# A change to a kernel

A Trainium2 kernel in raw Bass. Each change is traced through the code before it is run; then its result is given, and at the end why.

## The inputs

From the reference program:

~~~python
D_MODEL = 1024
BATCH = 1
SEQ = 256
DEPTH = 2
N_HEADS = 16
N_KV_GROUPS = 2
HEADS_PER_GROUP = N_HEADS // N_KV_GROUPS
HEAD_DIM = 64
N_KV_PARTS = 6
N_BRANCH = 3
L_CMP = 32
STRIDE_CMP = 16
L_SLC = 64
N_SEL = 16
WINDOW = 512
Q_CHUNK = 64
CONV_WIDTH = 31
FFN_HIDDEN = -(-(8 * D_MODEL) // (3 * 256)) * 256
EPS = 1e-6
NEG = -1e30
FORCE = 1e9
DEPTH_2 = 1
N_MEM = 256
D_MIX = D_MODEL
ML_HEADS = 4
ML_DH = D_MIX // 2 // ML_HEADS
ML_W = ML_HEADS * ML_DH
ML_CHUNK = 64
CONV_W = 4
FX_HEADS = 8
FX_DH = (D_MIX - ML_W) // FX_HEADS
FX_W = FX_HEADS * FX_DH
Q_BLOCK = 128
X_HEADS = 4
X_DH = D_MODEL // X_HEADS
D_FF = 4 * D_MODEL
IN_SIZES = (2 * ML_W, ML_W, ML_W, ML_HEADS, ML_HEADS, FX_W, FX_W, FX_W, FX_HEADS)
IN_COLS = 4 * ML_W + 2 * ML_HEADS + 3 * FX_W + FX_HEADS
_drawn_inputs = setup_inputs
def setup_inputs(seed=0):
    out = dict(first_inputs(seed))
    for name, value in second_inputs(seed + 1).items():
        if name != "x":
            out[name + "_2"] = value
    return out
def setup_inputs(seed=0):
    import zlib
    import numpy as np
    out = dict(_drawn_inputs(seed))
    spreads = {}
    factors = {'a_ln_b': 3.12,
     'cmp_pos_k': 8.0,
     'b_norm': 4.921,
     'ml_conv_b_2': 8.0,
     'ml_b_i_2': 64.0,
     'ml_b_f_2': 34.936,
     'fx_b_f_2': 26.168,
     'ln_x_2': 5.077,
     'ln_mem_2': 3.583}
    for name, (base, spread) in spreads.items():
        noise = np.random.default_rng([zlib.crc32(name.encode()), seed]).standard_normal(out[name].shape)
        drawn = base * np.exp(spread * noise) if base else spread * noise
        out[name] = __import__('jax').numpy.asarray(drawn.astype(out[name].dtype))
    for name, factor in factors.items():
        out[name] = (out[name] * factor).astype(out[name].dtype)
    return out
~~~

## The kernel

This version passes the check below. Parts that the changes do not touch are left out, as marked.

~~~python
from contextlib import ExitStack
import concourse.bass as bass
from concourse import mybir
F32 = mybir.dt.float32
F32R = mybir.dt.float32r
ACT = mybir.ActivationFunctionType
ALU = mybir.AluOpType
AX = mybir.AxisListType
P = 128
S, D = 256, 1024
TT = S // P
KT = D // P
# ... lines 13 to 19 left out
NCMP = 15
# ... lines 21 to 23 left out
D_FF = 4 * D
# ... lines 25 to 27 left out
XSCALE = (D // XH) ** -0.5
# ... lines 29 to 34 left out
def build_kernel(nc, a, out):
# ... lines 36 to 41 left out
    with ctx:
# ... lines 43 to 46 left out
        def sem(name):
            return ctx.enter_context(nc.semaphore(name))
        raw = [sb(f"raw{i}", [P, SLOT]) for i in range(RAWS)]
        split_slot = [halves(f"split{i}", [P, SLOT]) for i in range(SPLITS)]
        h = sb("h", [P, TT, D])
        scaled = sb("scaled", [P, TT, D])
# ... lines 53 to 55 left out
        actf = act[:, :]
# ... lines 57 to 62 left out
        gain_row = sb("gain_row", [P, D])
# ... lines 64 to 66 left out
        mean_w = sb("mean_w", [P, P])
# ... lines 68 to 74 left out
        nhalf = sb("nhalf", [P, 8])
        eps_col = sb("eps_col", [P, 1])
        posT = sb("posT", [P, 2, 32])
        soft = sb("soft", [P, 3, 800])
        softf = soft[:, :, :].rearrange("p a b -> p (a b)")
# ... lines 80 to 98 left out
        bank = [ctx.enter_context(nc.psum_tensor(f"bank{i}", [P, 512], F32)) for i in range(8)]
# ... lines 100 to 104 left out
        taps = vf[0:TAPS + TAPS2, 0:D]
# ... lines 106 to 111 left out
        diag = actf[:, 0:NDIAG * TAPG * P].rearrange("p (g t c) -> p g t c", t=TAPG, c=P)
        window = ptf[:, 0:2 * 32 * 2 * NCMP].rearrange("p (b l g n) -> p b l g n", b=2, l=32, g=GROUPS)
        BIAS = 416
        biases = actf[:, 0:HEADS * BIAS].rearrange("p (h c) -> p h c", c=BIAS)
        k2 = vf[:, 0:1024].rearrange("p (g b k) -> p g b k", g=GROUPS, b=2)
        vtok = vf[:, 1024:1536].rearrange("p (t b c) -> p t b c", t=TT, b=2)
        memk = actf[:, 0:2048].rearrange("p (f m) -> p f m", m=S)
        memv = actf[:, 2048:4096].rearrange("p (t c) -> p t c", t=TT)
        MLV = MLD + 1
        mlv = actf[:, 4096:4096 + TT * MLH * MLV].rearrange("p (t h c) -> p t h c", t=TT, c=MLV)
        mlo = actf[:, 5136:6160].rearrange("p (t c) -> p t c", t=TT)
        fxv = actf[:, 6160:7184].rearrange("p (t c) -> p t c", t=TT)
        row = scaled[0:FXH, :, :].rearrange("p a b -> p (a b)").rearrange("p (r t) -> p r t", t=S)
        memraw = actf[:, 0:2048].rearrange("p (t n) -> p t n", t=TT)
# ... lines 126 to 129 left out
                      slice(272, 287), slice(288, 544), slice(544, 800)]
        raw_loaded = [sem(f"raw_loaded{i}") for i in range(RAWS)]
        split_hi = sem("split_hi")
        split_lo = sem("split_lo")
        slots_used = sem("slots_used")
        x_loaded = [sem("x_loaded0"), sem("x_loaded1")]
        vecs_loaded = sem("vecs_loaded")
        taps_loaded = sem("taps_loaded")
        vecs_loaded_pool = sem("vecs_loaded_pool")
        vecs_loaded_sp = sem("vecs_loaded_sp")
        small_loaded = sem("small_loaded")
        mem_loaded = sem("mem_loaded")
        gains_loaded = sem("gains_loaded")
        last_gain_loaded = sem("last_gain_loaded")
        xn_hi = sem("xn_hi")
        ffa_hi = sem("ffa_hi")
        ffa_ready = sem("ffa_ready")
        conv_link = sem("conv_link")
        conv_dve = sem("conv_dve")
        silu_hi = sem("silu_hi")
        silu_lo = sem("silu_lo")
        o_hi = sem("o_hi")
        gates_copied = sem("gates_copied")
        out_stored = sem("out_stored")
        pool_step = sem("pool_step")
        consts_built = sem("consts_built")
        bias_built = sem("bias_built")
        h_ready = sem("h_ready")
        ss_ready = sem("ss_ready")
        ms_ready = sem("ms_ready")
        rstd_ready = sem("rstd_ready")
        root_diag_ready = sem("root_diag_ready")
        turned = sem("turned")
        xn_ready = sem("xn_ready")
        acc_done = sem("acc_done")
        out_ready = sem("out_ready")
        pre_turned = sem("pre_turned")
        pre_copied = sem("pre_copied")
        up_done = sem("up_done")
        gate_act = sem("gate_act")
        glu_done = sem("glu_done")
        diag_built = sem("diag_built")
        diag_used = sem("diag_used")
        conv_out = sem("conv_out")
# ... lines 174 to 182 stand in the diff
        kv_done = sem("kv_done")
        window_zero = sem("window_zero")
        window_ready = sem("window_ready")
        kv_dve = sem("kv_dve")
        kv_act = sem("kv_act")
        phi_done = sem("phi_done")
        q_done = sem("q_done")
        q_ready = sem("q_ready")
        score_done = sem("score_done")
        shifted = sem("shifted")
        exp_done = sem("exp_done")
        dve_link = sem("dve_link")
        act_link = sem("act_link")
        inverse_ready = sem("inverse_ready")
        coef_ready = sem("coef_ready")
        weighed = sem("weighed")
        p_turned = sem("p_turned")
        pt_dve = sem("pt_dve")
        pt_act = sem("pt_act")
        pv_done = sem("pv_done")
        o_ready = sem("o_ready")
        in2_done = sem("in2_done")
        in2_act = sem("in2_act")
        in2_dve = sem("in2_dve")
        conv4_done = sem("conv4_done")
        qk_ready = sem("qk_ready")
        rows_done = sem("rows_done")
        cols_turned = sem("cols_turned")
        xkv_done = sem("xkv_done")
        xkv_act = sem("xkv_act")
        ml_score = sem("ml_score")
        ml_shift = sem("ml_shift")
        ml_exp = sem("ml_exp")
        ml_weight = sem("ml_weight")
        ml_num = sem("ml_num")
        ml_copied = sem("ml_copied")
        ml_sq = sem("ml_sq")
        ml_ms = sem("ml_ms")
        ml_rstd = sem("ml_rstd")
        ml_out = sem("ml_out")
        ml_turned = sem("ml_turned")
        ml_ready = sem("ml_ready")
        chunks, chunk_of, freed, is_split, used_cols = [], {}, [], [], []
        def chunk(stage, parts, by=None, to_split=True, cols=SLOT):
# ... lines 227 to 245 left out
        def tall(stage, w, k, acc, tiles):
            chunk(stage, [(lambda s: kn(s, D, 2), by_rows(w)[:, k:k + 2, :])],
# ... lines 248 to 252 left out
        for c in range(KT):
            pair("pw1", a["a_pw1_w"][0], P * c, D + P * c, (up_done, c + 1))
# ... lines 255 to 271 left out
        wide("gates", a["b_w_in"][0], D, 48, (q_done, 1))
# ... lines 273 to 290 left out
        for c in range(2):
            half_rows("xkv_v", a["w_xkv_2"][0], D + 512 * c, (xkv_done, 4 + 2 * c + 2))
# ... lines 293 to 370 left out
                sp.wait_ge(out_ready, t + 1)
                sp.dma_start(out[0].rearrange("(t p) n -> p t n", p=P)[:, t, :],
                             scaled[:, t, :]).then_inc(out_stored, 16)
            sp.wait_ge(out_stored, 32)
        @block.gpsimd
        def _(pool):
            nc.gpsimd.memset(ident[:, :], 0.0).then_inc(pool_step, 1)
            nc.gpsimd.memset(nhalf[:, :], -0.5).then_inc(pool_step, 1)
            nc.gpsimd.memset(eps_col[:, :], EPS).then_inc(pool_step, 1)
            pool.wait_ge(pool_step, 3)
            nc.gpsimd.affine_select(out=ident[:, :], in_=ident[:, :], compare_op=ALU.not_equal, fill=1.0,
                                    base=0, pattern=[[-1, P]], channel_multiplier=1).then_inc(consts_built, 1)
            for dst, src in pool_loads:
                pool.dma_start(dst, src).then_inc(vecs_loaded_pool, 16)
            def root(k):
                for t in range(TT):
                    c = TT * k + t
                    pool.wait_ge(ss_ready, c + 1)
                    nc.gpsimd.tensor_scalar(msq[:, c:c + 1], ssq[:, c:c + 1], EPS, None,
                                            ALU.add).then_inc(ms_ready, 1)
                    pool.wait_ge(ms_ready, c + 1)
                    nc.gpsimd.tensor_tensor(rstd[:, c:c + 1], msq[:, c:c + 1], nhalf[:, 0:1],
                                            ALU.pow).then_inc(rstd_ready, 1)
            root(CONV)
            nc.gpsimd.memset(mean_w[:, :], 1.0 / D).then_inc(pool_step, 1)
            nc.gpsimd.memset(causal[:, :], 0.0).then_inc(pool_step, 1)
            nc.gpsimd.memset(causalT[:, :], 0.0).then_inc(pool_step, 1)
            nc.gpsimd.memset(valid[:, :], 1.0).then_inc(pool_step, 1)
            nc.gpsimd.memset(ones[:, :], 1.0).then_inc(pool_step, 1)
            nc.gpsimd.iota(dist8[:, 0:P], pattern=[[8, P]], base=0, channel_multiplier=-8,
                           allow_small_or_imprecise_dtypes=True).then_inc(pool_step, 1)
            nc.gpsimd.iota(dist8[:, P:3 * P], pattern=[[8, 2 * P]], base=-8 * P, channel_multiplier=-8,
                           allow_small_or_imprecise_dtypes=True).then_inc(pool_step, 1)
            nc.gpsimd.iota(dist8c[:, :, :], pattern=[[-8 * P, 2], [128, 16]], base=8 * 31,
                           channel_multiplier=-8, allow_small_or_imprecise_dtypes=True).then_inc(pool_step, 1)
            pool.wait_ge(pool_step, 11)
            def mask(m, pattern, base, step):
                nc.gpsimd.affine_select(out=m, in_=m, compare_op=ALU.is_ge, fill=NEG, base=base,
                                        pattern=pattern, channel_multiplier=step).then_inc(consts_built, 1)
            for m in (dist8, causal):
                mask(m[:, 0:P], [[-1, P]], 0, 1)
                mask(m[:, P:3 * P], [[-1, 2 * P]], P, 1)
            mask(dist8c[:, :, :], [[P, 2], [-16, 16]], -31, 1)
            mask(causalT[:, 0:2 * P], [[1, 2 * P]], 0, -1)
            mask(causalT[:, 2 * P:3 * P], [[1, P]], 0, -1)
            nc.gpsimd.affine_select(out=valid[:, :], in_=valid[:, :], compare_op=ALU.is_ge, fill=0.0,
                                    base=-31, pattern=[[0, 1]], channel_multiplier=1).then_inc(consts_built, 1)
            root(FFN0)
            pool.wait_ge(h_ready, h_count(FFN0, 1))
            pool.wait_ge(consts_built, 9)
            for i in range(HEADS):
                slope = 2.0 ** (-8.0 * (i + 1) / HEADS)
                nc.gpsimd.tensor_scalar(biases[:, i, 0:3 * P], dist8[:, :], slope, None, ALU.mult)
                nc.gpsimd.tensor_scalar(biases[:, i, 3 * P:3 * P + 32],
                                        dist8c[:, :, :].rearrange("p a b -> p (a b)"), slope, None,
                                        ALU.mult).then_inc(bias_built, 1)
            pool.wait_ge(h_ready, h_count(NSA, 0))
            nc.gpsimd.memset(ptf[:, 0:2 * 32 * 2 * NCMP], 0.0).then_inc(window_zero, 1)
            for k in (NSA, FFN1, MID, IN2, MEM):
                root(k)
            pool.wait_ge(ml_sq, 1)
            nc.gpsimd.tensor_scalar(den[:, 4, :], den[:, 3, :], 1.0 / MLD, EPS, ALU.mult,
                                    ALU.add).then_inc(ml_ms, 1)
            pool.wait_ge(ml_ms, 1)
            nc.gpsimd.tensor_tensor(den[:, 5, :], den[:, 4, :], nhalf[:, :], ALU.pow).then_inc(ml_rstd, 1)
            for k in (CROSS, FF, LAST):
                root(k)
        @block.scalar
        def _(sc):
            for dst, src in act_loads:
                sc.dma_start(dst, src).then_inc(vecs_loaded, 16)
            def split(c, m):
                sc.wait_ge(raw_loaded[c % RAWS], loads_through(c))
                if m >= SPLITS:
                    sc.wait_ge(*freed[of_split[m - SPLITS]])
                n = used_cols[c]
                nc.scalar.activation(split_slot[m % SPLITS][0][:, 0:n], raw[c % RAWS][:, 0:n],
                                     ACT.Copy).then_inc(split_hi, 1)
            through = splitter(split)
            def squares(k, src, ready, together=False):
                idx = turning.index(k) if k in turning else None
                def diagonal(t):
                    if idx:
                        sc.wait_ge(turned, 4 * idx)
                    sc.wait_ge(rstd_ready, TT * k + t + 1)
                    nc.scalar.activation(root_diag[:, t, :], ident[:, :], ACT.Copy,
                                         scale=rstd[:, TT * k + t:TT * k + t + 1]).then_inc(root_diag_ready, 1)
                for t in range(TT):
                    ready(t)
                    nc.scalar.activation(scaled[:, t, :], src[:, t, :], ACT.Square, scale=D ** -0.5,
                                         accum_out=ssq[:, TT * k + t:TT * k + t + 1]).then_inc(ss_ready, 1)
                    if idx is not None and not together:
                        diagonal(t)
                for t in range(TT if together else 0):
# ... lines 465 to 482 left out
            squares(CONV, h, lambda t: sc.wait_ge(x_loaded[t], 16), together=True)
            through(0)
            sc.wait_ge(pre_copied, 1)
            take_hi(CONV)
            def diagonals(g):
                ft, js = groups[g]
                if g >= NDIAG:
                    sc.wait_ge(diag_used, g - NDIAG + 1)
                for q, j in enumerate(js):
                    x = nc.scalar.activation(diag[:, g % NDIAG, q, :], ident[:, :], ACT.Copy,
                                             scale=tapT[:, ft, j:j + 1])
                x.then_inc(diag_built, 1)
            for ft in range(KT):
                through(chunk_of["pw1"][ft] + 2)
                sc.wait_ge(up_done, ft + 1)
                if ft >= 4:
                    sc.wait_ge(glu_done, ft - 3)
                nc.scalar.activation(softf[:, S * (ft % 4):S * (ft % 4) + S], bank[ft % 4][:, S:2 * S], ACT.Sigmoid,
                                     bias=vecT[:, col["a_pw1_b"] + 8 + ft:col["a_pw1_b"] + 9 + ft]
                                     ).then_inc(gate_act, 1)
                if ft == 0:
                    sc.wait_ge(pre_copied, 3)
                if ft < NDIAG:
                    diagonals(ft)
            through(chunk_of["pw2"][2])
            for b, name in enumerate(("phi_k_w2", "phi_v_w2")):
                sc.dma_start(phi2[:, b, :], a[name]).then_inc(small_loaded, 16)
            sc.dma_start(pw2_row, a["a_pw2_b"]).then_inc(small_loaded, 16)
            sc.wait_ge(pads_zero, 1)
            for b, (name, m) in enumerate((("fx_b_f_2", FXH), ("ml_b_f_2", MLH), ("ml_b_i_2", MLH))):
                sc.dma_start(gate_bias[0:m, b:b + 1], a[name].rearrange("a n -> n a")).then_inc(small_loaded, 16)
            sc.dma_start(gain_ml[:, :], a["ml_norm_2"].broadcast_to([P, MLH * MLD])).then_inc(gains_loaded, 16)
            built = NDIAG
            for ft in range(CONV_DVE, KT):
                used = max(g for g in range(len(groups)) if groups[g][0] == ft) + 1
                while built < min(used + NDIAG, len(groups)):
                    diagonals(built)
                    built += 1
                if ft != SHARED:
                    sc.wait_ge(diag_used, used)
                    nc.scalar.activation(v[:, ft, :], bank[ft][:, 0:S], ACT.Identity,
                                         bias=vecT[:, col["a_dw_b"] + ft:col["a_dw_b"] + ft + 1]
                                         ).then_inc(conv_out, 1)
            for j in range(2):
# ... lines 527 to 534 stand in the diff
                                     bias=vecT[:, col["a_ln_b"] + ft:col["a_ln_b"] + ft + 1],
                                     scale=vecT[:, col["a_ln_g"] + ft:col["a_ln_g"] + ft + 1]
                                     ).then_inc(silu_ready, 1)
            def ffn_act(which):
                stage = f"ffn{which}"
                for ft in range(FT):
                    through(chunk_of[stage + "_in"][ft] + 2)
                    n, b = UP0[stage] + ft, slice(S * (ft % 4), S * (ft % 4) + S)
                    sc.wait_ge(up_done, n + 1)
                    nc.scalar.activation(softf[:, b], bank[ft % 4][:, 0:S], ACT.Silu).then_inc(gate_act, 1)
                    sc.wait_ge(glu_done, n + 1)
                    if ft >= 4:
                        sc.wait_ge(*freed[chunk_of[stage + "_out"][ft // 2 - 2]])
                    nc.scalar.activation(ffa[0][:, ft % 4, :], ptf[:, b], ACT.Copy).then_inc(ffa_hi, 1)
            h_squares(FFN0)
            take_hi(FFN0)
            ffn_act(0)
            h_squares(NSA)
            take_hi(NSA)
            def nsa_exp(i):
                s = scores_of(i)
                sc.wait_ge(shifted, i + 1)
                for n, piece in enumerate(NSA_PIECES):
                    x = nc.scalar.activation(s[:, piece], s[:, piece], ACT.Exp, scale=-1.0,
                                             bias=nmax[:, i % 2, n:n + 1], accum_out=rsum[:, i % 2, n:n + 1])
                x.then_inc(exp_done, 1)
            sc.wait_ge(kv_done, 3)
            take_hi(NSA, 1)
            through(chunk_of["q"][0])
            for half in range(2):
                nc.scalar.activation(k2[DH * half:DH * half + DH, 1, :, :].rearrange("p b k -> p (b k)"),
                                     bank[5][DH:P, :], ACT.Copy).then_inc(kv_act, 1)
            through(chunk_of["q"][1])
            sc.wait_ge(phi_done, 2)
            nc.scalar.activation(hid[:, :, :].rearrange("p b n -> p (b n)"), bank[7][0:DH, 0:4 * NCMP],
                                 ACT.Silu).then_inc(kv_act, 1)
            sc.wait_ge(q_done, 1)
            nc.scalar.activation(gates[:, :, :].rearrange("p t c -> p (t c)"), bank[4][:, 0:96],
                                 ACT.Sigmoid).then_inc(q_ready, 1)
            for b in range(4):
                through(min(chunk_of["q"][b] + 2, chunk_of["q"][3] + 1))
                if b == 3:
                    nsa_exp(0)
                sc.wait_ge(q_done, b + 2)
# ... lines 579 to 609 left out
            sc.dma_start(gain_row[:, :], a["final_norm"].rearrange("(a n) -> a n", a=1)
                         .broadcast_to([P, D])).then_inc(gains_loaded, 16)
# ... lines 612 to 616 left out
            sc.dma_start(gain_row[:, :], a["ln_f_2"].rearrange("(a n) -> a n", a=1)
                         .broadcast_to([P, D])).then_inc(last_gain_loaded, 16)
# ... lines 619 to 657 left out
            def mlstm_exp(i):
                sc.wait_ge(ml_shift, i + 1)
                w = soft[:, i % 2, :]
                nc.scalar.activation(w[:, 0:S], w[:, 0:S], ACT.Exp, bias=rcol[:, 0, i:i + 1])
                nc.scalar.activation(w[:, S:3 * P], w[:, S:3 * P], ACT.Exp,
                                     bias=rcol[:, 1, i:i + 1]).then_inc(ml_exp, 1)
# ... lines 664 to 672 left out
            def fx_exp(i):
                n, s = HEADS + i, soft[:, i % 3, :]
                sc.wait_ge(shifted, n + 1)
                nc.scalar.activation(s[:, 0:P], s[:, 0:P], ACT.Exp, scale=-1.0, bias=nmax[:, i % 2, 0:1],
                                     accum_out=rsum[:, i % 2, 0:1])
                nc.scalar.activation(s[:, P:3 * P], s[:, P:3 * P], ACT.Exp, scale=-1.0,
                                     bias=nmax[:, i % 2, 1:2],
# ... lines 680 to 707 left out
            def x_exp(i):
                n = HEADS + FXH + i
                sc.wait_ge(shifted, n + 1)
                for t in range(TT):
                    x = nc.scalar.activation(soft[:, i % 2, S * t:S * t + S], bank[4 + i % 2][:, S * t:S * t + S],
                                             ACT.Exp, scale=XSCALE, bias=nmax[:, i % 2, 2 + t:3 + t],
# ... lines 714 to 739 left out
            for g in range(D_FF // S):
# ... lines 741 to 743 left out
                nc.scalar.activation(softf[:, 512 * (g % 3):512 * (g % 3) + 512], bank[g % 4][:, :],
# ... lines 745 to 752 left out
        def _(ve):
            links = [0]
            def link(x):
                links[0] += 1
                x.then_inc(dve_link, 1)
                ve.wait_ge(dve_link, links[0])
# ... lines 759 to 776 left out
            def add(k):
                last = last_before(k)
                through(last + 1)
                for n, (t, c) in enumerate(ends(k)):
# ... lines 781 to 784 left out
                    x = nc.vector.tensor_tensor(part, part, bank[4 + 2 * t + c][:, :], ALU.add)
# ... lines 786 to 794 left out
            def glu_pw1(ft):
# ... lines 796 to 798 left out
                nc.vector.scalar_tensor_tensor(
                    out=u[:, ft, PAD:PAD + S], in0=bank[ft % 4][:, 0:S], scalar=vecT[:, b:b + 1],
                    in1=softf[:, S * (ft % 4):S * (ft % 4) + S], op0=ALU.add, op1=ALU.mult).then_inc(glu_done, 1)
            glu_pw1(0)
            ve.wait_ge(pre_turned, 2)
            nc.vector.tensor_copy(tapT[:, :, :].rearrange("p k c -> p (k c)"),
                                  bank[5][:, 0:KT * (TAPS + TAPS2)]).then_inc(pre_copied, 1)
            ve.wait_ge(pre_turned, 3)
            nc.vector.tensor_copy(posT[:, :, :].rearrange("p b l -> p (b l)"), bank[6][:, 0:64]).then_inc(pre_copied, 1)
            glu_pw1(1)
            ve.wait_ge(pre_copied, 3)
            tasks = [lambda ft=ft: glu_pw1(ft) for ft in range(2, KT)]
            tasks += [lambda j=j: through(chunk_of["pw2"][j]) for j in range(3)]
            ve.wait_ge(glu_done, 2)
            taps_done, tap_done = 0, {}
            for fts in ((0, 1), (2, 3, SHARED)):
                for j in range(TAPS):
                    if j % 4 == 3 and tasks:
                        tasks.pop(0)()
                    if SHARED in fts and j == SHARED_TAPS:
                        fts = fts[:-1]
                    for f, ft in enumerate(fts):
                        tap, dst, src = tapT[:, ft, j:j + 1], v[:, ft, :], u[:, ft, j:j + S]
                        b = col["a_dw_b"] + ft
                        if j == 0:
                            ve.wait_ge(glu_done, ft + 1)
                            x = nc.vector.tensor_scalar(dst, src, tap, vecT[:, b:b + 1], ALU.mult, ALU.add)
                        else:
                            ve.wait_ge(conv_link, tap_done[ft])
                            x = nc.vector.scalar_tensor_tensor(out=dst, in0=src, scalar=tap, in1=dst,
                                                               op0=ALU.mult, op1=ALU.add)
                        if j == TAPS - 1:
                            x.then_inc(conv_dve, 1)
                        else:
                            taps_done += 1
                            tap_done[ft] = taps_done
                            x.then_inc(conv_link, 1)
            ve.wait_ge(diag_used, 1 + max(g for g in range(len(groups)) if groups[g][0] == SHARED))
            ve.wait_ge(conv_link, tap_done[SHARED])
            nc.vector.tensor_tensor(v[:, SHARED, :], v[:, SHARED, :], bank[SHARED][:, 0:S],
                                    ALU.add).then_inc(conv_dve, 1)
            for task in tasks:
                task()
            ve.wait_ge(stat_done, 1)
            for j in range(2):
# ... lines 844 to 861 stand in the diff
                                        ALU.mult).then_inc(normed, 1)
            def silu_halves(g):
                ve.wait_ge(silu_ready, 2 * g + 2)
                part = (slice(None), slice(2 * g, 2 * g + 2))
                nc.vector.tensor_copy(xn[0][part], v[part]).then_inc(silu_hi, 1)
                ve.wait_ge(silu_hi, g + 1)
                less_hi(xn[1][part], v[part], xn[0][part]).then_inc(silu_lo, 1)
            normalise(0)
            normalise(1)
            for g in range(4):
                silu_halves(g)
                if g + 2 < 4:
                    normalise(g + 2)
            def norm(k):
                add(k)
                take(k)
                through(last_before(k) + 3)
            def glu(which):
                stage = f"ffn{which}"
                for ft in range(FT):
                    through(chunk_of[stage + "_in"][ft] + 2)
                    n, b = UP0[stage] + ft, slice(S * (ft % 4), S * (ft % 4) + S)
                    ve.wait_ge(gate_act, n + 1)
                    nc.vector.tensor_tensor(ptf[:, b], bank[ft % 4][:, S:2 * S], softf[:, b],
                                            ALU.mult).then_inc(glu_done, 1)
                    ve.wait_ge(ffa_hi, FT * which + ft + 1)
                    less_hi(ffa[1][:, ft % 4, :], ptf[:, b], ffa[0][:, ft % 4, :]).then_inc(ffa_ready, 1)
            norm(FFN0)
            glu(0)
            norm(NSA)
            ve.wait_ge(kv_done, 1)
            ve.wait_ge(window_zero, 1)
            for b in range(2):
                kv = bank[4][:, S * b:S * b + S].rearrange("p (n l) -> p l n", l=16)
                for part in range(2):
                    ls = slice(16 * part, 16 * part + 16)
                    for g in range(GROUPS):
                        half = slice(DH * g, DH * g + DH)
                        nc.vector.tensor_tensor(window[half, b, ls, g, :], kv[half, :, part:part + NCMP],
                                                posT[half, b, ls].unsqueeze(2).broadcast_to([DH, 16, NCMP]),
                                                ALU.add).then_inc(window_ready, 1)
            ve.wait_ge(kv_done, 3)
            take(NSA, 1)
# ... lines 905 to 914 left out
            link(nc.vector.tensor_scalar(gates[:, 0, 0:HEADS], gates[:, 0, 0:HEADS], valid[:, 0:1], None, ALU.mult))
            gate_of = gates[:, :, :].rearrange("p t (b h) -> p t b h", b=3)
            through(chunk_of["q"][3] + 1)
            def nsa_shift(i):
# ... lines 919 to 922 left out
                for n, piece in enumerate(NSA_PIECES):
                    t, branch = n // 3, n % 3
                    if branch == 0:
                        src, bias = bank[i % 2][:, piece], biases[:, i, 3 * P + 16 * t:3 * P + 16 * t + NCMP]
                    elif t == 0:
                        src, bias = bank[i % 2][:, piece], biases[:, i, 0:P]
                    else:
                        src, bias = bank[2 + i % 2][:, S * (branch - 1):S * branch], biases[:, i, P:3 * P]
                    x = nc.vector.tensor_tensor_reduce(out=scores_of(i)[:, piece], in0=src, in1=bias,
                                                       scale=-DH ** -0.5, scalar=3e38, op0=ALU.add, op1=ALU.min,
                                                       accum_out=nmax[:, i % 2, n:n + 1])
                x.then_inc(shifted, 1)
            def nsa_inverse(i):
                ve.wait_ge(exp_done, i + 1)
                nc.vector.reciprocal(rcol[:, 0, 0:6], rsum[:, i % 2, :]).then_inc(inverse_ready, 1)
# ... lines 938 to 981 left out
            add(MID)
# ... lines 983 to 991 left out
            for group in range(2):
                through(chunk_of["ml_qk"][2 * group + 1] + 2)
                ve.wait_ge(in2_act, 2 * group + 2)
                for j in range(TAPS2):
                    for f in range(4):
# ... lines 997 to 999 left out
                        if j == 0:
                            b = col["ml_conv_b_2"] + ft
                            x = nc.vector.tensor_scalar(v[:, ft, :], src, tap, vecT[:, b:b + 1], ALU.mult, ALU.add)
                        else:
                            ve.wait_ge(dve_link, before + 12 * group + 4 * (j - 1) + f + 1)
                            x = nc.vector.scalar_tensor_tensor(out=v[:, ft, :], in0=src, scalar=tap, in1=v[:, ft, :],
                                                               op0=ALU.mult, op1=ALU.add)
# ... lines 1007 to 1029 left out
            for b in range(2):
                x = nc.vector.tensor_scalar(row[:, b, :], bank[6][0:FXH, S * b:S * b + S], gate_bias[:, b:b + 1],
                                            None, ALU.add)
            link(x)
# ... lines 1034 to 1037 left out
            nc.vector.tensor_scalar(row[:, 4:6, :], row[:, 2:4, :], 1.0, None, ALU.add).then_inc(rows_done, 1)
            ve.wait_ge(act_link, 2)
            link(nc.vector.scalar_tensor_tensor(out=row[:, 4:6, :], in0=row[:, 4:6, :], scalar=1.0,
                                                in1=row[:, 2:4, :], op0=ALU.subtract, op1=ALU.subtract))
            link(nc.vector.tensor_tensor(row[:, 6:8, :], row[:, 6:8, :], row[:, 4:6, :], ALU.subtract))
            link(nc.vector.scalar_tensor_tensor(out=row[:, 2:4, :], in0=row[:, 0:2, :], scalar=0.0,
                                                in1=row[:, 6:8, :], op0=ALU.min, op1=ALU.subtract))
            one = ones[0:FXH, 0:1].broadcast_to([FXH, S])
            for b in range(2):
                x = nc.vector.tensor_tensor_scan(row[:, 4 + b, :], one, row[:, 2 + b, :], 0.0, ALU.mult, ALU.add)
            link(x)
            nc.vector.tensor_scalar(row[:, 0, :], row[:, 4, :], -float(DH) ** 0.5, None, ALU.mult)
            link(nc.vector.scalar_tensor_tensor(out=row[:, 1, :], in0=bank[7][0:FXH, 0:S], scalar=gate_bias[:, 2:3],
                                                in1=row[:, 5, :], op0=ALU.add, op1=ALU.subtract))
            link(nc.vector.tensor_tensor_scan(row[:, 6, :], one, row[:, 1, :], 0.0, ALU.mult, ALU.max))
# ... lines 1053 to 1059 left out
            def ml_shifted(i):
# ... lines 1061 to 1063 left out
                nc.vector.tensor_tensor(w[:, 0:S], m[:, 0:S], causalT[:, 0:S], ALU.add)
                nc.vector.tensor_tensor(w[:, S:3 * P], m[:, P:S], causalT[:, S:3 * P], ALU.add).then_inc(ml_shift, 1)
# ... lines 1066 to 1091 left out
            link(nc.vector.scalar_tensor_tensor(out=den[:, 0, :], in0=d, scalar=-1.0, in1=d, op0=ALU.mult, op1=ALU.max))
            link(nc.vector.tensor_tensor(den[:, 1, :].rearrange("p (t h) -> p t h", t=TT),
                                         den[:, 0, :].rearrange("p (t h) -> p t h", t=TT),
                                         expm[:, :, 0:MLH], ALU.max))
            link(nc.vector.reciprocal(den[:, 2, :], den[:, 1, :]))
            nc.vector.tensor_tensor(num[:, :, 0:MLD], num[:, :, 0:MLD],
                                    den[:, 2, :].unsqueeze(2).broadcast_to([P, 8, MLD]), ALU.mult
                                    ).then_inc(ml_copied, 1)
            def fx_shift(i):
# ... lines 1101 to 1105 left out
                nc.vector.tensor_tensor_reduce(out=s[:, 0:P], in0=b[:, 0:P], in1=causal[:, 0:P],
                                               scale=-DH ** -0.5, scalar=3e38, op0=ALU.add, op1=ALU.min,
                                               accum_out=nmax[:, i % 2, 0:1])
                nc.vector.tensor_tensor_reduce(out=s[:, P:3 * P], in0=b[:, P:3 * P], in1=causal[:, P:3 * P],
                                               scale=-DH ** -0.5, scalar=3e38, op0=ALU.add, op1=ALU.min,
                                               accum_out=nmax[:, i % 2, 1:2]).then_inc(shifted, 1)
            def row_weigh(n, i, pieces, buffer):
                ve.wait_ge(exp_done, n + 1)
                link(nc.vector.reciprocal(coef[:, i % 2, 0:2], rsum[:, i % 2, 0:2]))
# ... lines 1115 to 1125 left out
            for i in range(FXH):
# ... lines 1127 to 1132 left out
                if i == 1:
                    ve.wait_ge(act_link, 4)
                    nc.vector.tensor_reduce(den[:, 3, :], mlsq, AX.X, ALU.add).then_inc(ml_sq, 1)
                if i == 4:
                    ve.wait_ge(ml_rstd, 1)
                    link(nc.vector.tensor_tensor(num[:, :, 0:MLD], num[:, :, 0:MLD],
                                                 den[:, 5, :].unsqueeze(2).broadcast_to([P, 8, MLD]), ALU.mult))
# ... lines 1140 to 1150 left out
            def x_shift(i):
                ve.wait_ge(score_done, HEADS + FXH + i + 1)
                link(nc.vector.tensor_reduce(nmax[:, i % 2, 0:2], bank[4 + i % 2][:, :]
# ... lines 1154 to 1174 left out
            for g in range(D_FF // S):
# ... lines 1176 to 1178 left out
                nc.vector.scalar_tensor_tensor(out=ptf[:, b], in0=bank[g % 4][:, :], scalar=0.0,
                                               in1=softf[:, 512 * (g % 3):512 * (g % 3) + 512],
# ... lines 1181 to 1185 left out
            add(LAST)
# ... lines 1187 to 1193 left out
        def _(te):
            mm = nc.tensor.matmul
# ... lines 1196 to 1207 left out
            def mm3(dst, left, right, start, stop):
                mm(dst, left[0], right[0], start=start, stop=False)
                mm(dst, left[0], right[1], start=False, stop=False)
                return mm(dst, left[1], right[0], start=False, stop=stop)
# ... lines 1212 to 1214 left out
            def turn(k, src=h):
                idx = turning.index(k)
                for t in range(TT):
                    te.wait_ge(root_diag_ready, TT * idx + t + 1)
                    for kt in range(KT):
                        x = mm(bank[kt // 2][:, S * (kt % 2) + P * t:S * (kt % 2) + P * t + P],
# ... lines 1221 to 1254 left out
            def residual_product(stage, bias=False, ready=None, free=None, heads_in=None):
                for col_half in range(2):
                    for half in range(2):
                        c, w = weights(stage, 2 * col_half + half, 4)
                        for t in range(TT):
# ... lines 1260 to 1262 left out
                            if bias and half == 0:
                                mm(dst, ones[0:1, :], pw2_row[0:1, 512 * col_half:512 * col_half + 512],
                                   start=True, stop=False)
                            x = tokens(dst, w, ALL, t, 4 * half, 4 * half + 4, first=not bias,
# ... lines 1267 to 1281 left out
                                    kt == 0, kt == count - 1)
                        if kt == count - 1:
                            x.then_inc(acc_done, 1)
                if 2 * g + 2 < count:
                    used(c, x)
            te.wait_ge(consts_built, 1)
            te.wait_ge(vecs_loaded, 16 * len(act_loads))
            te.wait_ge(vecs_loaded_pool, 16 * len(pool_loads))
            te.wait_ge(vecs_loaded_sp, 16 * len(sp_loads))
            nc.tensor.transpose(bank[4][:, 0:P], vecs, ident[:, :]).then_inc(pre_turned, 1)
            turn(CONV)
            def turn_taps():
                te.wait_ge(taps_loaded, 16 * len(tap_loads))
                m = TAPS + TAPS2
                for k in range(KT):
                    x = nc.tensor.transpose(bank[5][:, m * k:m * k + m], taps[:, P * k:P * k + P], ident[0:m, 0:m])
                x.then_inc(pre_turned, 1)
                for b in range(2):
                    x = nc.tensor.transpose(bank[6][:, 32 * b:32 * b + 32], pos[:, P * b:P * b + P], ident[0:32, 0:32])
                x.then_inc(pre_turned, 1)
            for ft in range(KT):
                feature_pair("pw1", ft, ft % 4, (glu_done, ft - 3) if ft >= 4 else None,
                             xn_before[CONV] if ft == 0 else None)
                if ft == 0:
                    turn_taps()
            def mean(ft, dst, src, stage):
                x = mm(dst, mean_w[:, :], src, start=ft == 0, stop=ft == KT - 1)
                if ft == KT - 1:
                    x.then_inc(stat_done, 1)
            te.wait_ge(pads_zero, 2)
            te.wait_ge(consts_built, 9)
            for g, (ft, js) in enumerate(groups):
                te.wait_ge(glu_done, ft + 1)
                te.wait_ge(diag_built, g + 1)
                for q, j in enumerate(js):
                    x = mm(bank[ft][:, 0:S], diag[:, g % NDIAG, q, :], u[:, ft, j:j + S],
                           start=j == pe_taps[ft][0], stop=j == TAPS - 1)
                x.then_inc(diag_used, 1)
            te.wait_ge(glu_done, KT)
            order = list(range(SHARED + 1, KT)) + list(range(SHARED + 1))
            for n, ft in enumerate(order):
                if ft > SHARED:
                    te.wait_ge(conv_out, ft - SHARED)
                else:
# ... lines 1326 to 1333 stand in the diff
                stage = f"ffn{which}"
                turn(k)
                for g in range(FC + 1):
                    if g < FC:
                        for ft in (2 * g, 2 * g + 1):
                            feature_pair(stage + "_in", ft, ft % 4,
                                         (glu_done, UP0[stage] + ft - 3) if ft >= 4 else None,
                                         xn_before[k] if ft == 0 else None)
                    if g:
                        down(stage + "_out", g - 1, FT, FT * which + 2 * g)
            ffn(FFN0, 0)
            turn(NSA)
            feature_pair("kv", 0, 4, ready=xn_before[NSA])
            feature_pair("kv", 1, 5)
            c, w = weights("kv", 2, KT)
            for t in range(TT):
                x = tokens(bank[6][:, S * t:S * t + S], w, ALL, t)
            used(c, x)
            te.wait_ge(window_ready, 8)
            for b in range(2):
                c, w = weights("phi", b, 1)
                w = w[:, :].rearrange("p (l e) -> p l e", e=DH)
                for l in range(32):
                    x = mm(bank[7][0:DH, 2 * NCMP * b:2 * NCMP * b + 2 * NCMP], w[:, l, :],
                           window[:, b, l, :, :].rearrange("p g n -> p (g n)"), start=l == 0, stop=l == 31)
                used(c, x)
            lanes = [slice(0, DH), slice(DH, P)]
            def nsa_score(p):
                if p:
                    te.wait_ge(shifted, 2 * p)
                g = p // (HEADS // GROUPS // 2)
                for e in range(2):
                    mm(bank[e][:, 0:2 * P], qT[lanes[e], p, 0:P], k2[lanes[e], g, :, 0:P], start=True, stop=True)
                for t in range(TT):
                    for e in range(2):
                        mm(bank[e][:, S + 16 * t:S + 16 * t + NCMP], qT[lanes[e], p, tok(t)], kcmp[lanes[e], g, :],
                           start=True, stop=True)
                for e in range(2):
                    mm(bank[2 + e][:, :], qT[lanes[e], p, P:S], k2[lanes[e], g, :, :].rearrange("p b k -> p (b k)"),
                       start=True, stop=True).then_inc(score_done, 1)
            te.wait_ge(xn_ready, xn_before[NSA] + 8)
            c, w = weights("gates", 0, KT)
            for t in range(TT):
                x = tokens(bank[4][:, 48 * t:48 * t + 48], w, ALL, t)
            used(c, x)
            for b in range(4):
# ... lines 1380 to 1387 left out
                if b == 0:
                    te.wait_ge(kv_act, 3)
                    te.wait_ge(small_loaded, 16 * 6)
                    for e in range(2):
                        mm(bank[7][DH * e:DH * e + DH, 64:64 + GROUPS * NCMP], phi2[:, 0, :], hid[:, 0, :],
                           start=True, stop=True)
                    for g in range(GROUPS):
                        x = mm(bank[7][0:NCMP, P + DH * g:P + DH * g + DH],
# ... lines 1396 to 1410 left out
            def nsa_pv(p):
# ... lines 1412 to 1419 left out
                for b in range(2):
                    for e in range(2):
                        mm(dst[e], vtok[:, 0, b, d], w[e][:, 384 * b:384 * b + S], start=b == 0, stop=False)
                    for e in range(2):
                        mm(dst[e][:, P:S], vtok[:, 1, b, d], w[e][:, 384 * b + S:384 * b + 384],
                           start=False, stop=False)
                for e in range(2):
                    mm(dst[e], vcmp[:, d], w[e][0:NCMP, 768:1024], start=False, stop=True).then_inc(pv_done, 1)
# ... lines 1428 to 1468 left out
            def all_rows(i):
                return ident[0:FXH, i:i + 1].broadcast_to([FXH, P])
            def mlstm_score(i):
# ... lines 1472 to 1474 left out
                mm(m[:, 0:S], all_rows(i), row[:, 7, :], start=True, stop=True)
                mm(s[:, 0:S], v[:, 4 + i, 0:P], v[:, i, :], start=True, stop=True)
                mm(s[:, S:3 * P], v[:, 4 + i, P:S], v[:, i, P:S], start=True, stop=True).then_inc(ml_score, 1)
            def mlstm_pv(i):
# ... lines 1479 to 1482 left out
                mm(dst[:, 0:MLV], p[:, 0:P], mlv[:, 0, i, :], start=True, stop=True)
                mm(dst[:, MLV:2 * MLV], p[:, P:S], mlv[:, 0, i, :], start=True, stop=False)
                mm(dst[:, MLV:2 * MLV], p[:, S:3 * P], mlv[:, 1, i, :], start=False, stop=True).then_inc(ml_num, 1)
# ... lines 1486 to 1510 left out
            def fx_score(i):
# ... lines 1512 to 1518 left out
                for t, cols, keys in ((0, slice(0, P), slice(0, P)), (1, slice(P, 3 * P), slice(0, S))):
                    mm(s[:, cols], qT[e, j, tok(t)], qT[e, 4 + j, keys], start=True, stop=False)
                    x = mm(s[:, cols], all_rows(i), row[:, 0, keys], start=False, stop=True)
# ... lines 1522 to 1535 left out
            def fx_pv(i):
# ... lines 1537 to 1542 left out
                mm(dst[:, 0:S], fxv[:, 0, d], pt[:, i % 2, 0:S], start=True, stop=False)
                mm(dst[:, P:S], fxv[:, 1, d], pt[:, i % 2, S:3 * P], start=False, stop=True).then_inc(pv_done, 1)
# ... lines 1545 to 1563 left out
            def x_score(i):
                if i >= 2:
                    te.wait_ge(exp_done, HEADS + FXH + i - 1)
                for t in range(TT):
                    for k in range(2):
                        x = mm(bank[4 + i % 2][:, S * t:S * t + S], qT[:, 2 * i + k, tok(t)],
# ... lines 1570 to 1587 left out
            def x_pv(i):
                te.wait_ge(pt_act, HEADS + FXH + i + 1)
                for half in range(2):
                    at = S * i + P * half
                    for k in range(2):
                        x = mm(bank[i][:, S * half:S * half + S], memv[:, k, at:at + P],
# ... lines 1594 to 1616 left out
def kernel(**inputs):
# ... lines 1618 to 1625 left out
    out = nc.dram_tensor("out", (1, S, D), F32, kind="ExternalOutput").ap()
# ... lines 1627 to 1629 left out
~~~

## The check

Each version is built for the chip and then run in the instruction-level simulator with its race detector on. The run must end, and the outputs must be finite and agree with the reference within bounds. A version can fail by a data race, a semaphore race, a deadlock, NaN or inf, wrong values, a read of memory that it has not written, or a refusal by the build. The simulator fills memory that was never written with NaN and refuses most reads of bytes that still belong to an earlier tile.

## Change 1, to the kernel above

~~~diff
--- before.py
+++ after.py
@@ -174,9 +174,8 @@
         stat_done = sem("stat_done")
         centred = sem("centred")
         squared = sem("squared")
-        squares_summed = sem("squares_summed")
-        halved = sem("halved")
-        std_ready = sem("std_ready")
+        var_ready = sem("var_ready")
+        rows_ready = sem("rows_ready")
         normed = sem("normed")
         silu_ready = sem("silu_ready")
         pads_zero = sem("pads_zero")
@@ -527,8 +526,6 @@
                 sc.wait_ge(centred, j + 1)
                 nc.scalar.activation(actf[:, D * j:D * j + D], vf[:, D * j:D * j + D],
                                      ACT.Square).then_inc(squared, 1)
-            sc.wait_ge(stat_done, 2)
-            nc.scalar.activation(softf[:, 0:S], bank[1][:, 0:S], ACT.Sqrt, bias=eps_col[:, :]).then_inc(std_ready, 1)
             for ft in range(KT):
                 sc.wait_ge(normed, ft // 2 + 1)
                 nc.scalar.activation(v[:, ft, :], v[:, ft, :], ACT.Silu,
@@ -844,18 +841,7 @@
                 part = v[:, 4 * j:4 * j + 4, :]
                 nc.vector.tensor_tensor(part, part, bank[0][:, 0:S].unsqueeze(1).broadcast_to([P, 4, S]),
                                         ALU.subtract).then_inc(centred, 1)
-            for j in range(2):
-                ve.wait_ge(squared, j + 1)
-                x = nc.vector.tensor_tensor(actf[:, D * j:D * j + 512], actf[:, D * j:D * j + 512],
-                                            actf[:, D * j + 512:D * j + D], ALU.add)
-                if j == 0:
-                    x.then_inc(halved, 1)
-            ve.wait_ge(halved, 1)
-            link(x)
-            link(nc.vector.tensor_tensor(actf[:, 0:512], actf[:, 0:512], actf[:, D:D + 512], ALU.add))
-            nc.vector.tensor_tensor(actf[:, 0:S], actf[:, 0:S], actf[:, S:2 * S], ALU.add).then_inc(squares_summed, 1)
-            ve.wait_ge(std_ready, 1)
-            link(nc.vector.reciprocal(softf[:, S:2 * S], softf[:, 0:S]))
+            ve.wait_ge(rows_ready, 1)
             def normalise(g):
                 part = v[:, 2 * g:2 * g + 2, :]
                 nc.vector.tensor_tensor(part, part, softf[:, S:2 * S].unsqueeze(1).broadcast_to([P, 2, S]),
@@ -1326,8 +1312,12 @@
                     te.wait_ge(conv_dve, ft + 1)
                 x = mm(bank[0][:, 0:S], mean_w[:, :], v[:, ft, :], start=n == 0, stop=n == KT - 1)
             x.then_inc(stat_done, 1)
-            te.wait_ge(squares_summed, 1)
-            mm(bank[1][:, 0:S], mean_w[:, :], actf[:, 0:S], start=True, stop=True).then_inc(stat_done, 1)
+            for j in range(2):
+                te.wait_ge(squared, j + 1)
+                for q in range(4):
+                    x = mm(bank[1][:, 0:S], mean_w[:, :], actf[:, D * j + S * q:D * j + S * q + S],
+                           start=j == q == 0, stop=j == 1 and q == 3)
+            x.then_inc(stat_done, 1)
             te.wait_ge(small_loaded, 16 * 6)
             residual_product("pw2", bias=True, ready=lambda kt: (silu_lo, kt // 2 + 1))
             def ffn(k, which):
~~~

### Trace

1. The diff in order, without judgement.
 - Declarations: `squares_summed`, `halved` and `std_ready` go. `var_ready` and `rows_ready` come.
 - Scalar queue: the wait `stat_done` 2 goes, and so does the `ACT.Sqrt` from `bank[1][:, 0:S]` into `softf[:, 0:S]` with its `std_ready` increment.
 - Vector queue: the sums over `actf` go, with `halved`, `squares_summed`, three `link` calls, the `std_ready` wait and the reciprocal into `softf[:, S:2 * S]`. One line comes: `ve.wait_ge(rows_ready, 1)`.
 - Tensor queue: the wait on `squares_summed` and one matmul become two waits on `squared` and eight matmuls into `bank[1][:, 0:S]`, with `stat_done` on the last.

2. Does any left-over line still name a removed semaphore? The printed uses of `squares_summed` are the Vector increment and the Tensor wait, both removed. `halved` has its increment and its wait, both in the removed block. `std_ready` has the Scalar increment and the Vector wait, both removed. No printed line keeps a dangling name, so that concern closes there.

3. Do the eight matmuls form the right sum? `squared` is incremented by `.then_inc(squared, 1)` after each `ACT.Square` over `actf[:, D * j:D * j + D]`, with D = 1024.
 - j = 0: the wait is for 1; q = 0..3 reads columns 0:256, 256:512, 512:768, 768:1024.
 - j = 1: the wait is for 2; q = 0..3 reads 1024:1280 up to 1792:2048.
 Eight blocks of S = 256 cover the 2048 columns, one block per feature tile. `mean_w` holds 1/D, so the product is the mean of the squares of the centred values.

4. Are the start and stop flags right? `start=j == q == 0` means j == q and q == 0, so it is true only for (0, 0). For (1, 1) it is false, since q is 1. `stop` is true only for (1, 3). The Trainium skill's PSUM page states that the first matmul of a group clears the written bits of its bank and quadrants, and later ones add. The mean group in `bank[0]` is a different bank and has already ended. The output is 256 fp32 columns, 1 KiB, within one 2 KiB bank. This closes.

5. Can the new matmuls collide with a reader of `bank[1]`? The last printed glu reads of that bank are by `glu_pw1(1)` and `glu_pw1(5)`, and the Scalar sigmoid for the same tile precedes each through `gate_act`. The Tensor queue has `te.wait_ge(glu_done, KT)` before the mean loop, which covers them. The removed Sqrt was the only printed later reader of the variance in `bank[1]`. Closed by that wait.

6. Are the squares stable when Tensor reads them? `actf` also holds `diag`, overwritten by the squares. The squares follow `centred`, which follows `stat_done` 1, which comes after every diag matmul on the Tensor queue. The Vector adds that used to overwrite `actf` in place are gone. Closed.

7. `stat_done` after the change: the mean group brings it to 1, and the last variance matmul brings it to 2. The Vector wait `ve.wait_ge(stat_done, 1)` stays. The Scalar wait for 2 is gone, and no printed line consumes the 2. The question is then who turns `bank[1]` into the reciprocal root.

8. Who writes `softf[:, S:2 * S]` for `normalise`? Its operand remains `softf[:, S:2 * S].unsqueeze(1).broadcast_to([P, 2, S])`. The previous writer of the inverse deviation was the removed reciprocal. The other printed earlier write is the pw1 sigmoid with `ft % 4 == 1`, whose last trip is ft = 5. Those bytes would hold gate values for tile 5 rather than the inverse deviation. This would give wrong values if execution reached it.

9. Who increments `rows_ready`? The new line is `ve.wait_ge(rows_ready, 1)`. The diff contains two mentions of the name: the declaration and this wait. `var_ready` has only its declaration. Could a left-out line hold the increment? The name did not exist in the kernel before the change, so no untouched line can use it, and the changed lines are all in the diff.

10. Could a hunk be missing from the diff? The offsets answer that: hunk 1 starts at 174/174 and loses one line. Hunk 2 is 527/526 and loses two. Hunk 3 is 844/841 and loses eleven. Hunk 4 is 1326/1312, an offset of 14, which equals 1 + 2 + 11. No hunk between them adds lines unnoticed, and the Pool block gains no variance step. The similarly named `rows_done` is a separate semaphore used later.

11. Following the stall: Vector issues both `centred` subtractions, then waits for `rows_ready` at 1 with the value at 0. `normalise(0)` never issues, so `normed` stays 0. Scalar finishes both squares, then sits at `sc.wait_ge(normed, 1)` for ft = 0. `silu_ready` stays 0, so `silu_halves(0)` could not run either, and `silu_lo` stays 0. Tensor finishes the variance group and enters `residual_product("pw2", ...)`, whose readiness is `(silu_lo, 1)` at kt = 0. Pool waits in `root(FFN0)` for sums of squares that Scalar never reaches. SP's output store waits for `out_ready`. Every queue ends blocked.

12. Ranking: the wait in step 9 comes before the stale read in step 8 on the Vector queue, and it stalls on every schedule. The stale rows are therefore never read. The new matmuls raised no fault that would stop the run earlier. The forecast is a hang at `ve.wait_ge(rows_ready, 1)`. The change looks like half of a rework, its variance-to-root step absent, rather than a deliberate timing stub.

Verdict before the run: it deadlocks (chance of passing: 2 in 100).

### Result

The version deadlocked.

~~~text
DeadlockException: Deadlock detected!
simulate(): machine quiescent with 64 timeline(s) still parked — deadlock:
  core 0 I-103: parked on SemWait { wait: SyncWait { sync_type: semaphore, id: 105, ant_name: Some("split_lo"), wait_mode: sem_ge_imm, wait_value: Some(12), wait_reg: None }, receive_overhead_ns: 0 }
  core 0 I-2472: parked on SemWait { wait: SyncWait { sync_type: semaphore, id: 151, ant_name: Some("rows_ready"), wait_mode: sem_ge_imm, wait_value: Some(1), wait_reg: None }, receive_overhead_ns: 7 }
  core 0 I-4460: parked on SemWait { wait: SyncWait { sync_type: semaphore, id: 123, ant_name: Some("silu_lo"), wait_mode: sem_ge_imm, wait_value: Some(1), wait_reg: None }, receive_overhead_ns: 29 }
[cut]
~~~

## Trying a fix

Steps 9 and 11 found it: I-2472 is Vector parked on `rows_ready` at 1, and I-4460 is Tensor parked on `silu_lo` at 1. The repair must supply variance plus `EPS`, the power -0.5 and both increments; Vector stages `bank[1]` because Pool cannot read PSUM.

~~~diff
--- before.py
+++ after.py
@@ -415,4 +415,7 @@
             nc.gpsimd.affine_select(out=valid[:, :], in_=valid[:, :], compare_op=ALU.is_ge, fill=0.0,
                                     base=-31, pattern=[[0, 1]], channel_multiplier=1).then_inc(consts_built, 1)
+            pool.wait_ge(var_ready, 1)
+            nc.gpsimd.tensor_tensor(softf[:, S:2 * S], softf[:, 0:S], nhalf[:, 0:1].broadcast_to([P, S]),
+                                    ALU.pow).then_inc(rows_ready, 1)
             root(FFN0)
             pool.wait_ge(h_ready, h_count(FFN0, 1))
@@ -842,4 +845,6 @@
                 nc.vector.tensor_tensor(part, part, bank[0][:, 0:S].unsqueeze(1).broadcast_to([P, 4, S]),
                                         ALU.subtract).then_inc(centred, 1)
+            ve.wait_ge(stat_done, 2)
+            nc.vector.tensor_scalar(softf[:, 0:S], bank[1][:, 0:S], EPS, None, ALU.add).then_inc(var_ready, 1)
             ve.wait_ge(rows_ready, 1)
             def normalise(g):
~~~

Both new waits now have producers, and `stat_done` 2 orders Vector after the squares and the last gate reads, so `softf` is free and the centred values are settled. Pool reaches the power after its masks, which Tensor needs earlier. The remaining risks are the broadcast exponent on Pool, and a left-out wait that counts `dve_link` absolutely after three links went. Both look small. Chance of passing: 87 in 100.

The patched version passed the check.

The run confirms that the two hunks together supply what the wait on `rows_ready` lacked; neither was tested alone, and nothing was run on a chip. It is a cure: Vector's `stat_done` wait is the data dependence on the variance, not spare order. Scalar stays free of the root, so the change's aim is kept. The forecast's left-out `dve_link` count was a guess, and no such fault showed. `eps_col` keeps its memset but has no printed reader.

## Why change 1 failed

The rule comes from the code: a wait for at least 1 needs an instruction that increments its semaphore. Before the change, Scalar's Sqrt raised `std_ready`, and Vector's wait and linked reciprocal put the inverse deviation into place before `normalise(0)`. A chip would hang too (not run), since the Trainium skill's hang guide names an unsatisfiable semaphore wait as a cause.

The trace in hindsight. The forecast was right, and for the real cause. Step 9 decided it, and step 10's sum (1 + 2 + 11 = 14) recounts correctly. Step 10 concludes too much from it: the offsets show no net gain or loss of lines before hunk 4, but cannot show a hunk after it or one that replaces lines one for one. The increment is excluded by step 9's reading of the diff, not by the offsets.

Step 11's "SP's output store waits for `out_ready`" is a guess over left-out lines: SP likely parks earlier, on the wait for `split_lo` at 12. Step 5's `gate_act` ordering also rests on left-out lines of `glu_pw1`.

The result settles the Vector and Tensor stalls. Step 8's stale gate values were a true second fault, hidden by the hang. The patched version does not have it, because Pool writes `softf[:, S:2 * S]` before `rows_ready` is incremented.

To carry over. When a change adds a wait or renames a semaphore, find for each wait the increments that bring the semaphore to its count, and the instruction that writes the bytes then read; a semaphore that is waited on but never incremented marks a missing producer.
